# A change to a kernel

A Trainium2 kernel in Tile for eight cores. Each change is traced through the code before it is run; then its result is given, and at the end why.

## The inputs

From the reference program:

~~~python
D_MODEL = 1024
BATCH = 1
SEQ = 512
DEPTH = 2
N_META = 16
BLOCK_Q = 128
MIX_WIDTH = D_MODEL // 2
V_HEAD_DIM = 64
MLA_HEADS = MIX_WIDTH // V_HEAD_DIM
QK_NOPE_DIM = 64
QK_ROPE_DIM = 32
QK_HEAD_DIM = QK_NOPE_DIM + QK_ROPE_DIM
Q_LORA_RANK = 3 * D_MODEL // 8
KV_LORA_RANK = D_MODEL // 4
ROPE_BASE = 10000.0
CONV_WIDTH = MIX_WIDTH
CONV_K = 3
S5_WIDTH = MIX_WIDTH
S5_GROUP = 16
S5_GROUPS = S5_WIDTH // S5_GROUP
S5_STATE = 64
N_BRANCH = 3
D_FF = 128 * ((8 * D_MODEL // 3 + 127) // 128)
ALPHA = (2.0 * DEPTH) ** 0.25
BETA = (8.0 * DEPTH) ** -0.25
LN_EPS = 1e-5
RMS_EPS = 1e-6
IN_SPLITS = (Q_LORA_RANK, KV_LORA_RANK, QK_ROPE_DIM, CONV_WIDTH, CONV_WIDTH, CONV_WIDTH, S5_WIDTH, N_BRANCH * D_MODEL)
D_IN = sum(IN_SPLITS)
kernel_name = "hybrid_mla_shortconv_s5_deepnorm_macaron"
~~~

The reference program's inputs, by name, type and shape, before any split over the cores:

~~~text
x: bfloat16 [1, 512, 1024]
meta: bfloat16 [16, 1024]
ffn1_w_gate: bfloat16 [2, 1024, 2816]
ffn1_w_up: bfloat16 [2, 1024, 2816]
ffn1_w_down: bfloat16 [2, 2816, 1024]
ln1_g: bfloat16 [2, 1024]
ln1_b: bfloat16 [2, 1024]
w_in: bfloat16 [2, 1024, 5792]
mla_q_norm_g: bfloat16 [2, 384]
mla_w_uq: bfloat16 [2, 384, 768]
mla_kv_norm_g: bfloat16 [2, 256]
mla_w_ukv: bfloat16 [2, 256, 1024]
mla_w_o: bfloat16 [2, 512, 1024]
conv_w: bfloat16 [2, 3, 512]
conv_b: bfloat16 [2, 512]
conv_w_out: bfloat16 [2, 512, 1024]
s5_a_re: bfloat16 [2, 32, 64]
s5_a_im: bfloat16 [2, 32, 64]
s5_log_dt: bfloat16 [2, 32]
s5_b_re: bfloat16 [2, 32, 64, 16]
s5_b_im: bfloat16 [2, 32, 64, 16]
s5_c_re: bfloat16 [2, 32, 16, 64]
s5_c_im: bfloat16 [2, 32, 16, 64]
s5_d: bfloat16 [2, 32, 16]
s5_w_glu: bfloat16 [2, 512, 512]
s5_b_glu: bfloat16 [2, 512]
s5_w_out: bfloat16 [2, 512, 1024]
w_o: bfloat16 [2, 1024, 1024]
ln2_g: bfloat16 [2, 1024]
ln2_b: bfloat16 [2, 1024]
ffn2_w_gate: bfloat16 [2, 1024, 2816]
ffn2_w_up: bfloat16 [2, 1024, 2816]
ffn2_w_down: bfloat16 [2, 2816, 1024]
ln3_g: bfloat16 [2, 1024]
ln3_b: bfloat16 [2, 1024]
~~~

## The kernel

This version passes the check below. Parts that the changes do not touch are left out, as marked.

~~~python
import math
import numpy as np
import ml_dtypes
from concourse import mybir
import concourse.bass as bass
G = [list(range(8))]
ACT = mybir.ActivationFunctionType
OP = mybir.AluOpType
BF = mybir.dt.bfloat16
F32 = mybir.dt.float32
I32 = mybir.dt.int32
T, H, S, NT, F = 528, 264, 8, 33, 8
QB = 88
ALPHA = math.sqrt(2.0)
PI = math.pi
TURN = 6.283185
MAGIC = 1.5 * 2.0 ** 23
def input_shard_spec():
    a = ("core_a", "core_b", "hbm")
    col = (None, None, a)
    row = (None, a, None)
    return {
# ... lines 23 to 37 left out
    tq = np.ones((128, T), np.float32)
# ... lines 39 to 60 left out
def kernel(tc, ins, outs):
    nc = tc.nc
    V, A, P, PE, SP = nc.vector, nc.scalar, nc.gpsimd, nc.tensor, nc.sync
    from contextlib import ExitStack
    es = ExitStack()
    with es:
# ... lines 67 to 70 left out
        sp = es.enter_context(tc.sbuf_pool(name="sp", bufs=2))
        pp = es.enter_context(tc.psum_pool(name="pp", bufs=2))
        ps1 = es.enter_context(tc.psum_pool(name="ps1", bufs=4))
        def pair():
            return pp.tile([128, 2, 512], F32, name="pair", tag="pair")
        def single(shape=(128, 512), dt=F32):
            return ps1.tile(list(shape), dt, name="single", tag="single")
        k_id, k_cst, k_f32 = _consts()
        ident = cp.tile([128, 128], BF, name="ident")[:]
        SP.dma_start(out=ident, in_=nc.inline_tensor(k_id, name="kident")[:, :])
        cst = cp.tile([128, 128 + QB + 2], BF, name="cst")
        sel, mask, selr = cst[:, 0:128], cst[:, 128:128 + QB], cst[:, 128 + QB:130 + QB]
        tqd = cp.tile([128, T + 256], F32, name="tqd")
        tq, dup, identf = tqd[:, 0:T], tqd[:, T:T + 128], tqd[:, T + 128:T + 256]
        m8 = [cp.tile([128, 8, H], BF, name="m8%d" % h) for h in range(2)]
        xg = [[cp.tile([128, 8, H], BF, name="xg%d%d" % (h, i)) for i in range(2)] for h in range(2)]
        rv = [cp.tile([128, 8, H], BF, name="rv%d" % h) for h in range(2)]
        cg = [cp.tile([128, 6, H], BF, name="cg%d" % h) for h in range(2)]
        eb = [cp.tile([128, 16, H], BF, name="eb%d" % h) for h in range(2)]
# ... lines 90 to 99 left out
        def nxt():
            nsem[0] += 1
            return cc.sems[nsem[0] - 1]
        def reduce_scatter(h, i):
            s = nxt()
            inc = cc.remote_dma_broadcast_einops(rv[h][:], m8[h][:], remote_sem=s,
                                                 rearrange="R p S f -> S p R f")
            cc.wait_inc(s, inc, acquire=[rv[h][:]])
        def gather(dst, src, pat, **sizes):
            s = nxt()
            inc = cc.remote_dma_broadcast_einops(dst, src, remote_sem=s, repeat=pat, sizes=sizes or None)
            cc.wait_inc(s, inc, acquire=[dst])
        def tmp2(tag):
            t = sp.tile([128, 2, 2, H], BF, name="t" + tag, tag=tag, bufs=1)
            return t[:].rearrange("p a b t -> p (a b t)")
        def tmp3(tag):
            t = sp.tile([128, 3, H], F32, name="t" + tag, tag=tag, bufs=1)
            return t[:].rearrange("p a t -> p (a t)").bitcast(BF)[:, 0:1024]
# ... lines 118 to 123 left out
        def load_block(i):
            t0, n, r = blocks[i]
            src = ins["meta"][:, :] if r is None else ins["x"][0, r:r + n, :]
            SP.dma_start(out=xr[i][0:n, :], in_=src)
# ... lines 128 to 131 left out
        W = [dict(), dict()]
        gates = cp.tile([1, 64], BF, name="gates")
        hist = []
        def paced(out, in_):
            if len(hist) > 1:
                n = len(hist)
                SP.dma_start(out=gates[0:1, n % 64:n % 64 + 1], in_=hist[-2])
            SP.dma_start(out=out, in_=in_)
            v = out[0:1] if len(out.shape) == 2 else out[0:1, 0]
            hist.append(v[0:1, 0:1])
        def load_ffn_paced(l, nm):
            alloc_ffn(l, nm)
            wg, wu, wd = W[l][nm]
            for t, n in ((wg, "_w_gate"), (wu, "_w_up")):
                src = ins[nm + n][l].rearrange("(k p) c -> p k c", p=128)
                for k in range(0, 8, 4):
                    paced(t[:, k:k + 4], src[:, k:k + 4])
            d = ins[nm + "_w_down"][l]
            for k in range(2):
                paced(wd[:, k], d[128 * k:128 * k + 128])
            paced(wd[0:96, 2], d[256:352])
        def alloc_ffn(l, nm):
            wg = ffp.tile([128, 8, 352], BF, name="wg", tag="wg")
            wu = ffp.tile([128, 8, 352], BF, name="wu", tag="wu")
            wd = ffp.tile([128, 3, 1024], BF, name="wd", tag="wd")
            W[l][nm] = (wg, wu, wd)
        def load_gate(l, nm):
            alloc_ffn(l, nm)
            SP.dma_start(out=W[l][nm][0][:], in_=ins[nm + "_w_gate"][l].rearrange("(k p) c -> p k c", p=128))
        def load_up(l, nm):
            SP.dma_start(out=W[l][nm][1][:], in_=ins[nm + "_w_up"][l].rearrange("(k p) c -> p k c", p=128))
        def load_ffn(l, nm):
            load_gate(l, nm)
            load_up(l, nm)
        def load_down(l, nm):
            wd = W[l][nm][2]
            d = ins[nm + "_w_down"][l]
            SP.dma_start(out=wd[:, 0:2, :], in_=d[0:256].rearrange("(k p) c -> p k c", p=128))
            SP.dma_start(out=wd[0:96, 2, :], in_=d[256:352])
        def load_win(l):
            w = wp.tile([128, 8, 768], BF, name="win", tag="win")
            src = ins["w_in"][l].rearrange("(k p) c -> p k c", p=128)
            P.memset(w[:, :, 80:96], 0.0)
            paced(w[:, :, 0:48], src[:, :, bass.ds(pid * 48, 48)])
            paced(w[:, :, 48:80], src[:, :, bass.ds(pid * 32 + 384, 32)])
            paced(w[:, :, 96:128], src[:, :, 640:672])
            for j, off in enumerate((672 + 512, 672 + 1536, 672, 672 + 1024)):
                paced(w[:, :, 128 + 64 * j:192 + 64 * j],
                             src[:, :, bass.ds(pid * 64 + off, 64)])
            for i in range(3):
                paced(w[:, :, 384 + 128 * i:512 + 128 * i],
                             src[:, :, bass.ds(pid * 128 + 2720 + 1024 * i, 128)])
            W[l]["in"] = w
        def prep_mix(l):
            uq = W[l]["uq"]
            P.tensor_scalar(uq[:, :, 96:112], uq[:, :, 80:96], -1.0, 0.0, OP.mult, OP.add)
            P.tensor_copy(uq[:, :, 112:128], uq[:, :, 64:80])
        def load_mix(l):
            d = W[l]
            uq = wp.tile([128, 3, 128], BF, name="uq", tag="uq")
            wkv = wp.tile([128, 2, 128], BF, name="wkv", tag="wkv")
            wout = wp.tile([128, 3, 4, 128], BF, name="wout", tag="wout")
            glu = wp.tile([128, 4, 128], BF, name="glu", tag="glu")
            wo = wp.tile([128, 1024], BF, name="wo", tag="wo")
            def rows(dst, name, k):
                src = ins[name][l].rearrange("(r k j) c -> k r j c", r=8, k=k)
                for i in range(k):
                    SP.dma_start(out=dst[:, i], in_=src[i])
# ... lines 200 to 208 left out
        lnraw = cp.tile([96, 128], BF, name="lnraw")
        prm = cp.tile([128, 3, 4], BF, name="prm")
        braw = cp.tile([128, 2, 4, 16], BF, name="braw")
        craw = cp.tile([128, 2, 2, 64], BF, name="craw")
        sm = cp.tile([128, 2, 8], BF, name="sm")
# ... lines 214 to 230 left out
        cw = cp.tile([64, 6], BF, name="cw")
        SP.dma_start(out=cw[:], in_=ins["conv_w"].rearrange("l k c -> c (l k)"))
        SP.dma_start(out=sm[0:64, :, 3:4], in_=ins["conv_b"].rearrange("l c -> c l").unsqueeze(2))
        SP.dma_start(out=sm[64:128, :, 4:5], in_=ins["s5_b_glu"].rearrange("l c -> c l").unsqueeze(2))
        SP.dma_start(out=sm[64:128, :, 5:6], in_=ins["s5_d"].rearrange("l g h -> (g h) l").unsqueeze(2))
        SP.dma_start(out=sm[0:48, :, 6:7], in_=ins["mla_q_norm_g"].rearrange("l c -> c l").unsqueeze(2))
        SP.dma_start(out=sm[48:80, :, 6:7], in_=ins["mla_kv_norm_g"].rearrange("l c -> c l").unsqueeze(2))
        load_win(0)
        SP.dma_start(out=cst[:], in_=nc.inline_tensor(k_cst, name="kcst")[:, :])
# ... lines 240 to 243 left out
        def transpose_block(i):
            t0, n, r = blocks[i]
            h, t0 = divmod(t0, H)
            ps = single((128, 8, 128), BF)
            for f in range(8):
                PE.transpose(ps[:, f, 0:n], xr[i][0:n, f * 128:f * 128 + 128], idn[i])
            (V.tensor_copy if i % 2 else A.copy)(xg[h][1][:, :, t0:t0 + n], ps[:, :, 0:n])
        for i in (1, 0, 2):
            transpose_block(i)
        xown = [None, None]
        def own0(h):
            xo = xp.tile([128, 8, NT], F32, name="xr%d" % h, tag="xr%d" % h)
            V.tensor_copy(xo[:], xg[h][1][:, :, bass.ds(pidv * NT, NT)])
            xown[h] = xo
        ones = cp.tile([128, 128], BF, name="ones")
        P.memset(ones[:], 1.0 / 1024)
        lnp = cp.tile([128, 6, 2, 8], BF, name="lnp")
        lnE = cp.tile([128, 6, 2, 8, NT], BF, name="lnE")
        def prep_ln():
            ps = single((128, 1024), BF)
            PE.transpose(ps[:, 0:96], lnraw[:, :], ident[0:96, 0:96])
            V.tensor_copy(lnp[:].rearrange("p a l f -> p (a l f)"), ps[:, 0:96])
            for a in range(6):
                P.tensor_copy(lnE[:, a].rearrange("p l f t -> p (l f) t"),
                              lnp[:, a].rearrange("p l f -> p (l f)").unsqueeze(2).broadcast_to([128, 16, NT]))
        smf = cp.tile([128, 2, 8], F32, name="smf")
        tabC = cp.tile([128, 4, T], BF, name="tabC")
        tabS = cp.tile([128, 4, T], BF, name="tabS")
        mag = cp.tile([128, 4], F32, name="mag")
        BT = cp.tile([128, 8, 128], BF, name="BT")
        CT = cp.tile([128, 8, 128], BF, name="CT")
        CTn = cp.tile([128, 4, 128], BF, name="CTn")
        Dm = cp.tile([128, 2, 128], BF, name="Dm")
        bgl = cp.tile([128, 2], F32, name="bgl")
        th = cp.tile([128, 4], F32, name="th")
        posi, pos = tmp2("z1").bitcast(I32), tmp2("z0").bitcast(F32)
        def phases(l):
            if l == 0:
                P.iota(posi, pattern=[[1, T]], base=0, channel_multiplier=0)
                P.tensor_copy(pos, posi)
            E = P if l else V
            ars = []
            for j, tag in enumerate(("pr", "qr", "bs", "z1")):
                i, ph = 2 * l + j // 2, (0.25, 0.0)[j % 2]
                ar = tmp2(tag).bitcast(F32)
                if l:
                    an = tabS[:, 2:4].rearrange("p a t -> p (a t)").bitcast(F32)
                else:
                    an = sp.tile([128, 3, H], F32, name="an", tag="gt1", bufs=1)[:].rearrange("p a t -> p (a t)")[:, 0:T]
                E.tensor_scalar(ar, pos, th[:, i:i + 1], ph, OP.mult, OP.add)
                E.tensor_scalar(an, ar, MAGIC, -MAGIC, OP.add, OP.add)
                E.tensor_sub(ar, ar, an)
                ars.append(ar)
            return ars
        def tables(l, ars):
            for j, ar in enumerate(ars):
                A.activation((tabC, tabS)[j % 2][:, 2 * l + j // 2, :], ar, ACT.Sin, scale=TURN)
        def transpose8(src, dst):
            ps = single((128, 8, 128), BF)
            sv = src.rearrange("p l t c x -> p (l t c) x")
            for i in range(8):
                PE.transpose(ps[:, i, :], sv[:, i, :], ident)
            V.tensor_copy(dst[:], ps[:])
        def prep_small():
            P.tensor_copy(smf[:], sm[:])
            P.tensor_copy(smf[0:64, :, 0:3], cw[:].rearrange("p (l k) -> p l k", l=2))
            P.tensor_scalar(bgl[:], smf[:, :, 4], 0.5, 0.0, OP.mult, OP.add)
            for l in range(2):
                P.tensor_scalar(Dm[:, l], ident, smf[:, l, 5:6], 0.0, OP.mult, OP.add)
        def prep_s5():
            pf = cp.tile([128, 3, 4], F32, name="pf")
            V.tensor_copy(pf[:], prm[:])
            are, aim = pf[:, 0, :], pf[:, 1, :]
            def t4(nm):
                return cp.tile([128, 4], F32, name=nm)
# ... lines 319 to 324 left out
            nn = cp.tile([128, 2, 4], F32, name="nn")
            V.tensor_scalar(th[:], th[:], 1 / (2 * PI), None, OP.mult)
            V.tensor_scalar(nn[:, 0], th[:], MAGIC, -MAGIC, OP.add, OP.add)
            V.tensor_sub(th[:], th[:], nn[:, 0])
            sc = cp.tile([128, 2, 4], F32, name="sc")
            V.tensor_scalar(sc[:, 0], th[:], 0.25, None, OP.add)
            V.tensor_copy(sc[:, 1], th[:])
            V.tensor_scalar(nn[:], sc[:], MAGIC, -MAGIC, OP.add, OP.add)
            V.tensor_sub(sc[:], sc[:], nn[:])
            yield
            ars = phases(0)
            yield
            A.activation(sc[:], sc[:], ACT.Sin, scale=TURN)
            tables(0, ars)
            yield
            X = tmp3("gt0").rearrange("p (l t c x) -> p l t c x", l=2, t=2, c=2)
            Y = tmp3("gt1").rearrange("p (l t c x) -> p l t c x", l=2, t=2, c=2)
# ... lines 342 to 362 left out
            b1 = cp.tile([128, 4, 16], F32, name="b1")
            b2 = cp.tile([128, 4, 16], F32, name="b2")
            bb = cp.tile([128, 2, 2, 2, 16], F32, name="bb")
# ... lines 366 to 382 left out
            mk = cp.tile([128, 4], F32, name="mk")
# ... lines 384 to 394 left out
            def __init__(self, h):
                self.h = h
            def rhs(self, f):
                return xg[self.h][1][:, f]
            def out(self, ap):
                return ap
        class XG:
            def __init__(self, t):
                self.t = t
            def rhs(self, f):
                return self.t[:, :, f * NT:f * NT + NT]
            def out(self, ap):
                return ap.rearrange("p (s t) -> p s t", s=8)
        xcur = [X0(0), X0(1)]
        xlow = [None, None]
        def evac_rows(h, mm, scale, on_dve=False):
            for j in range(4):
                ps = pair()
                for i in range(2):
                    mm(2 * j + i, ps[:, i, 0:H])
                o = m8[h][:].rearrange("p s (f t) -> p f s t", f=8)[:, 2 * j:2 * j + 2]
                src = ps[:, :, 0:H].rearrange("p f (s t) -> p f s t", s=8)
                if on_dve:
                    for i in range(2):
                        V.tensor_scalar(o[:, i], src[:, i], scale, None, OP.mult)
                else:
                    A.activation(o, src, ACT.Copy, scale=scale)
                yield
        def ffn(l, nm, h, ri, on_dve=False):
            wg, wu, wd = W[l][nm]
            x = xcur[h]
            hs = sp.tile([128, 3, H], BF, name="hs", tag="hs")
            for m in range(3):
                n = 128 if m < 2 else 96
                pg, pu = single(), single()
                t = sp.tile([128, H], F32, name="ft", tag="ft")
                for ps, w in ((pg, wg), (pu, wu)):
                    for f in range(8):
                        PE.matmul(x.out(ps[0:n, 0:H]), w[:, f, m * 128:m * 128 + n], x.rhs(f),
                                  start=f == 0, stop=f == 7)
                    if ps is pg:
                        A.activation(t[0:n], ps[0:n, 0:H], ACT.Tanh, scale=0.5)
                        yield
                V.scalar_tensor_tensor(t[0:n], t[0:n], 1.0, pg[0:n, 0:H], OP.add, OP.mult)
                V.tensor_mul(hs[0:n, m], t[0:n], pu[0:n, 0:H])
                yield
            def mm(f, out):
                for k in range(3):
                    n = 128 if k < 2 else 96
                    PE.matmul(out, wd[0:n, k, f * 128:f * 128 + 128], hs[0:n, k],
                              start=k == 0, stop=k == 2)
            yield from evac_rows(h, mm, 0.25, on_dve)
            reduce_scatter(h, ri)
        def rsqrt(v, n, p, tag):
            yi = sp.tile([128, n], I32, name="rq" + tag, tag="rq" + tag)
            y = yi[0:p].bitcast(F32)
            V.tensor_scalar(yi[0:p], v.bitcast(I32), 1, None, OP.logical_shift_right)
            V.tensor_scalar(yi[0:p], yi[0:p], -1.0, 1597463007.0, OP.mult, OP.add)
            t = sp.tile([128, n], F32, name="rt" + tag, tag="rt" + tag)
            V.tensor_mul(t[0:p], y, v)
            V.tensor_mul(t[0:p], t[0:p], y)
            V.scalar_tensor_tensor(t[0:p], t[0:p], -10.0 / 3.0, t[0:p], OP.add, OP.mult)
            V.scalar_tensor_tensor(y, t[0:p], 5.0, y, OP.add, OP.mult)
            return y
        def layer_norm(l, i, h, last=False):
            pz = single()
            for r in range(8):
                PE.matmul(pz[:, 0:H], ident, rv[h][:, r], start=r == 0, stop=r == 7)
            z = sp.tile([128, 8, NT], F32, name="lnz", tag="lnz")
            V.scalar_tensor_tensor(z[:].rearrange("p f t -> p (f t)"), xown[h][:].rearrange("p f t -> p (f t)"),
                                   ALPHA, pz[:, 0:H], OP.mult, OP.add)
            zz = sp.tile([128, 8, 2, NT], BF, name="zz", tag="zz")
            A.activation(zz[:, :, 1], z[:], ACT.Square)
            V.tensor_copy(zz[:, :, 0], z[:])
            yield
            ps = single()
            for f in range(8):
                PE.matmul(ps[:, 0:2 * NT], ones[:], zz[:, f].rearrange("p a t -> p (a t)"), start=f == 0, stop=f == 7)
            ms = sp.tile([128, NT], F32, name="lnm", tag="lnm")
            A.activation(ms[:], ps[:, 0:NT], ACT.Square)
            mb = ps[:, 0:NT].unsqueeze(1).broadcast_to([128, 8, NT])
            V.tensor_sub(z[:], z[:], mb)
            vr = sp.tile([128, NT], F32, name="lnv", tag="lnv")
            V.scalar_tensor_tensor(vr[:], ps[:, NT:2 * NT], 1e-5, ms[:], OP.add, OP.subtract)
            vr = rsqrt(vr[:], NT, 128, "ln")
            V.scalar_tensor_tensor(z[:], z[:], 0.375, vr.unsqueeze(1).broadcast_to([128, 8, NT]), OP.mult, OP.mult)
            yield
            xo = sp.tile([128, 8, NT], BF, name="xo", tag="xo")
            xf = xp.tile([128, 8, NT], F32, name="xr%d" % h, tag="xr%d" % h)
            V.tensor_mul(z[:], z[:], lnE[:, 2 * i, l])
            bE = lnE[:, 2 * i + 1, l]
            if i == 0:
                V.tensor_add(xf[:], z[:], bE)
                V.tensor_copy(xo[:], xf[:])
            else:
                V.tensor_add(xo[:], z[:], bE)
            xown[h] = xf
            if last:
                ps = single((128, 8, 128), BF)
                for f in range(8):
                    PE.transpose(ps[0:NT, f, :], xo[:, f, :], ident)
                xt = m8[h][0:NT].rearrange("p s f -> p (s f)")[:, 0:1024]
                V.tensor_copy(xt, ps[0:NT].rearrange("p f c -> p (f c)"))
                store(h, xt)
                return
            dst = xg[h][(l * 3 + i) % 2]
            gather(dst[:], xo[:].rearrange("p f t -> p (f t)"), "R p f -> S p R f")
            xcur[h] = XG(dst)
            if i:
                P.tensor_add(xf[:], z[:], bE)
            if i == 0:
                xl = sp.tile([128, 8, NT], BF, name="xl", tag="xl", bufs=1)
                V.tensor_sub(xl[:], xf[:], xo[:])
                low = xg[h][(l * 3 + i + 1) % 2]
                gather(low[:], xl[:].rearrange("p f t -> p (f t)"), "R p f -> S p R f")
                xlow[h] = XG(low)
        L = [dict(), dict()]
        def proj_tile(l, h, c0, out, fine=False):
            xs = [xcur[h], xlow[h]] if fine else [xcur[h]]
            for i, x in enumerate(xs):
                for f in range(8):
                    PE.matmul(x.out(out), W[l]["in"][:, f, c0:c0 + 128], x.rhs(f),
                              start=i + f == 0, stop=i == len(xs) - 1 and f == 7)
        def proj_a(l, h):
            d = L[h]
            ps = single()
            proj_tile(l, h, 0, ps[:, 0:H], fine=True)
            kc = d["kc"] = kcs[h]
            hs = slice(H * h, H * h + H)
            V.tensor_mul(kc[0:32], ps[96:128, 0:H], tqd[64:96, hs])
            V.tensor_mul(kc[32:64], ps[96:128, 0:H], tqd[96:128, hs])
            sq = sp.tile([128, H], BF, name="csq", tag="csq")
            A.activation(sq[0:80], ps[0:80, 0:H], ACT.Square)
            yield
            PE.matmul(ps[:, 0:H], sel[0:80], sq[0:80], start=False, stop=True, skip_group_check=True)
            cs = sp.tile([128, H], BF, name="cs", tag="cs")
            A.activation(cs[0:96], ps[0:96, 0:H], ACT.Copy, scale=smf[0:96, l, 6:7])
            gather(cg[h][:], cs[0:96], "R (k j) t -> S (R j) k t", k=6, j=16)
        def proj_b(l, h):
            d = L[h]
            p1 = single()
            proj_tile(l, h, 128, p1[:, 0:H], fine=True)
            bu = sp.tile([128, H], BF, name="bu%d" % h, tag="bu%d" % h, bufs=1)
            A.copy(bu[64:128], p1[64:128, 0:H])
            b32 = sp.tile([64, H], F32, name="b32", tag="b32", bufs=1)
            A.copy(b32[:], p1[0:64, 0:H])
            d["bu"] = bu
            yield
            p2 = single()
            proj_tile(l, h, 256, p2[:, 0:H], fine=True)
            xb = sp.tile([128, H], F32, name="xb", tag="xb")
            A.copy(xb[64:128], p2[0:64, 0:H])
            V.tensor_mul(uc[:, 2 + H * h:2 + H * h + H], p2[64:128, 0:H], xb[64:128])
            yield
            e2 = sp.tile([128, H], BF, name="e2", tag="e2")
            d["e2"] = e2
            y = sp.tile([64, H], F32, name="cy", tag="cy", bufs=1)
            y2 = sp.tile([64, H], F32, name="cy2", tag="cy2", bufs=1)
# ... lines 553 to 557 left out
            P.tensor_add(y[:], y[:], y2[:])
            P.tensor_mul(e2[0:64], y[:], b32[:])
            yield
            bs = sp.tile([128, 2, 2, H], BF, name="bs", tag="bs", bufs=1)
            for t in range(2):
                ps = pair()
                for c in range(2):
                    PE.matmul(ps[:, c, 0:H], BT[64:128, (l * 2 + t) * 2 + c, :], bu[64:128], start=True, stop=True)
                A.copy(bs[:, t], ps[:, :, 0:H])
            hs = slice(H * h, H * h + H)
            cb = tabC[:, 2 * l:2 * l + 2, hs].unsqueeze(2).broadcast_to([128, 2, 2, H])
            sb_ = tabS[:, 2 * l:2 * l + 2, hs].unsqueeze(2).broadcast_to([128, 2, 2, H])
            d["cb"], d["sb"] = cb, sb_
            pr = sp.tile([128, 2, 2, H], BF, name="pr", tag="pr", bufs=1)
            qr = sp.tile([128, 2, 2, H], BF, name="qr", tag="qr", bufs=1)
            for t in range(2):
                V.tensor_mul(pr[:, t], bs[:, t], cb[:, t])
                V.tensor_mul(qr[:, t], bs[:, t], sb_[:, t])
            V.tensor_add(bs[:, :, 0], pr[:, :, 0], qr[:, :, 1])
            V.tensor_sub(bs[:, :, 1], pr[:, :, 1], qr[:, :, 0])
            z = sp.tile([128, 2, 2, H], BF, name="z%d" % h, tag="z%d" % h, bufs=1)
            zp = L[0].get("z") if h else None
            d["z"] = z
            yield
            for t in range(2):
                if t:
                    yield
                for c in range(2):
                    V.tensor_tensor_scan(z[:, t, c], mag[:, 2 * l + t:2 * l + t + 1].broadcast_to([128, H]),
                                         bs[:, t, c],
                                         zp[:, t, c, H - 1:H] if h else 0.0, OP.mult, OP.add)
        def proj_c(l, h):
            d = L[h]
            gt = sp.tile([128, 3, H], F32, name="gt%d" % h, tag="gt%d" % h, bufs=1)
            for i in range(3):
                ps = single()
                proj_tile(l, h, 384 + 128 * i, ps[:, 0:H])
                A.activation(gt[:, i], ps[:, 0:H], ACT.Tanh, scale=0.5)
                d["gt"] = gt
                yield
        def s5_y(l, h):
            d = L[h]
            z = d["z"]
            pr = sp.tile([128, 2, 2, H], BF, name="pr2", tag="pr", bufs=1)
            qr = sp.tile([128, 2, 2, H], BF, name="qr2", tag="qr", bufs=1)
            for t in range(2):
                V.tensor_mul(pr[:, t], z[:, t], d["cb"][:, t])
                V.tensor_mul(qr[:, t], z[:, t], d["sb"][:, t])
            ps = single()
            y = ps[:, 0:H]
            PE.matmul(y, Dm[64:128, l], d["bu"][64:128], start=True, stop=False)
            for t in range(2):
                i = (l * 2 + t) * 2
                PE.matmul(y, CT[:, i], pr[:, t, 0], start=False, stop=False)
                PE.matmul(y, CT[:, i + 1], pr[:, t, 1], start=False, stop=False)
                PE.matmul(y, CTn[:, i // 2], qr[:, t, 1], start=False, stop=False)
                PE.matmul(y, CT[:, i + 1], qr[:, t, 0], start=False, stop=t == 1)
            r = slice(64, 128)
            sq = sp.tile([128, H], F32, name="gsq", tag="gsq", bufs=1)
            A.activation(sq[r], ps[r, 0:H], ACT.Square)
# ... lines 618 to 620 left out
            th = sp.tile([128, H], BF, name="gth", tag="gth")
            A.activation(th[r], sq[r], ACT.Tanh, scale=math.sqrt(2 / PI))
            yield
            V.scalar_tensor_tensor(d["e2"][r], th[r], 1.0, ps[r, 0:H], OP.add, OP.mult)
            gather(e2g[h], d["e2"][:], "R (k j) t -> S (R j) k t", k=8, j=16)
        def glu(l, h):
            d = L[h]
            ps = single()
            for k in range(4):
                PE.matmul(ps[:, 0:H], W[l]["glu"][:, k], e2g[h][:, 4 + k], start=k == 0, stop=k == 3)
            r = slice(64, 128)
            th = sp.tile([128, H], BF, name="uth", tag="gth")
            A.activation(th[r], ps[r, 0:H], ACT.Tanh, scale=0.25, bias=bgl[r, l:l + 1])
            e3 = sp.tile([128, H], BF, name="e3", tag="e3")
            V.scalar_tensor_tensor(e3[r], th[r], 1.0, d["e2"][r], OP.add, OP.mult)
            gather(e3g[h], e3[r], "R (k j) t -> S (R j) k t", k=4, j=16)
        def attn(l, h):
            d = L[h]
            c = cg[h]
            hs = slice(H * h, H * h + H)
            st = single()
            for b in range(3):
                PE.matmul(st[0:QB, 2 * b:2 * b + 2], c[:, 5, b * QB:b * QB + QB], selr, start=True, stop=True)
            v6 = sp.tile([128, 6], F32, name="v6", tag="v6")
            sv = st[0:QB, 0:6].rearrange("p (b a) -> p a b", a=2)
            V.tensor_scalar(v6[0:QB, 0:3], sv[:, 1], 1.0 / 256, 1e-6, OP.mult, OP.add)
            V.tensor_scalar(v6[0:QB, 3:6], sv[:, 0], 1.0 / 384, 1e-6, OP.mult, OP.add)
            rs = rsqrt(v6[0:QB], 6, QB, "at")
            V.tensor_scalar(rs[:, 0:3], rs[:, 0:3], 0.375, None, OP.mult)
            V.tensor_scalar(rs[:, 3:6], rs[:, 3:6], 0.375 * 96 ** -0.5, None, OP.mult)
            ps = single()
            for b in range(3):
                for k in range(2):
                    PE.matmul(ps[0:QB, b * 128:b * 128 + 128], c[:, 3 + k, b * QB:b * QB + QB], W[l]["wkv"][:, k],
                              start=k == 0, stop=k == 1)
            kt = kts[h]
            for b in range(3):
                V.tensor_scalar(kt[0:QB, b, 0:64], ps[0:QB, b * 128:b * 128 + 64], rs[:, b:b + 1], None, OP.mult)
                A.activation(vh[0:QB, 3 * h + b, 0:64], ps[0:QB, b * 128 + 64:b * 128 + 128], ACT.Copy, scale=rs[:, b:b + 1])
            ps = single()
            for k in range(3):
                PE.matmul(ps[:, 0:H], W[l]["uq"][:, k], c[:, k], start=k == 0, stop=k == 2)
            qf = sp.tile([128, H], F32, name="qf", tag="qf", bufs=1)
            V.tensor_mul(qf[:], ps[:, 0:H], tq[:, hs])
            qh = sp.tile([128, H], BF, name="qh", tag="qh")
            A.copy(qh[:], qf[:])
            ql = sp.tile([128, H], BF, name="ql", tag="ql")
            V.tensor_sub(ql[:], qf[:], qh[:])
            yield
            ps = single()
            PE.matmul(ps[:, 0:H], dup, d["kc"][:], start=True, stop=False)
            for b in range(3):
                PE.matmul(ps[:, b * QB:b * QB + QB], kt[0:QB, b], identf[0:QB, 0:QB], start=False, stop=b == 2)
            A.copy(kh[:, hs], ps[:, 0:H])
            V.tensor_sub(kl[:, hs], ps[:, 0:H], kh[:, hs])
            ot = sp.tile([64, H], BF, name="ot", tag="ot")
            yield
            pts = []
            def norm(qb):
                mx, pt, nk = pts[qb]
                V.reciprocal(mx[0:QB, 3:4], mx[0:QB, 2:3])
                V.tensor_scalar(pt[0:QB, 0:nk], pt[0:QB, 0:nk], mx[0:QB, 3:4], None, OP.mult)
            for qb in range(3):
                gb = 3 * h + qb
                nk = (gb + 1) * QB
                sf = pair()[:].rearrange("p a b -> p (a b)") if nk > 512 else single()[:]
                qs = qh[:, qb * QB:qb * QB + QB]
                lo = min(nk - QB, 512)
                segs = [(0, nk - QB), (nk - QB, nk)]
                base = nk - QB
                doff = base if nk <= 512 else 512
                qsl = ql[:, qb * QB:qb * QB + QB]
                for a, b in ((qs, kh), (qs, kl), (qsl, kh)):
                    if base:
                        PE.matmul(sf[0:QB, 0:base], a, b[:, 0:base], start=a is qs and b is kh,
                                  stop=a is qsl, skip_group_check=True)
                    PE.matmul(sf[0:QB, doff:doff + QB], a, b[:, base:nk],
                              start=a is qs and b is kh and (base == 0 or doff == 512), stop=False, skip_group_check=True)
                PE.matmul(sf[0:QB, doff:doff + QB], ident[0:QB, 0:QB], mask[0:QB], start=False, stop=True, skip_group_check=True)
                mx = sp.tile([128, 4], F32, name="mx", tag="mx")
                pt = sp.tile([128, 6 * QB], BF, name="pt", tag="pt", bufs=3)
                rq = rs[:, 3 + qb:4 + qb]
                if nk <= 512:
                    V.reduce_max(mx[0:QB, 0:1], sf[0:QB, 0:nk], axis=mybir.AxisListType.X)
                    V.tensor_scalar(mx[0:QB, 1:2], mx[0:QB, 0:1], rq, -1.0, OP.mult, OP.mult)
                    A.activation(pt[0:QB, 0:nk], sf[0:QB, 0:nk], ACT.Exp, bias=mx[0:QB, 1:2], scale=rq,
                                 accum_out=mx[0:QB, 2:3])
                else:
                    V.reduce_max(mx[0:QB, 0:1], sf[0:QB, 0:base], axis=mybir.AxisListType.X)
                    V.reduce_max(mx[0:QB, 1:2], sf[0:QB, doff:doff + QB], axis=mybir.AxisListType.X)
# ... lines 711 to 722 left out
            def tr(qb):
                mx, pt, nk = pts[qb]
                tp = single((128, 6 * QB), BF)
                for b in range(3 * h + qb + 1):
                    PE.transpose(tp[0:QB, b * QB:b * QB + QB], pt[0:QB, b * QB:b * QB + QB], ident[0:QB, 0:QB])
                pT = sp.tile([128, 6 * QB], BF, name="pT", tag="pT")
                A.copy(pT[0:QB, 0:nk], tp[0:QB, 0:nk])
                tcs.append(pT)
            def pv(qb):
                op = single()
                gb = 3 * h + qb
                for b in range(gb + 1):
                    PE.matmul(op[:, 0:QB], vh[0:QB, b, :], tcs[qb][0:QB, b * QB:b * QB + QB], start=b == 0, stop=b == gb)
                A.copy(ot[:, qb * QB:qb * QB + QB], op[0:64, 0:QB])
# ... lines 737 to 747 left out
        def mix(l, h):
# ... lines 749 to 751 left out
            for i, src in ((1, e2g[h]), (0, e4g[h]), (2, e3g[h])):
# ... lines 753 to 755 left out
                m = sp.tile([128, H], F32, name="mm", tag="mm", bufs=3)
# ... lines 757 to 759 left out
            mx = sp.tile([128, H], BF, name="mx", tag="mixb")
            V.scalar_tensor_tensor(mx[:], acc[2][:], 0.25, acc[0][:], OP.mult, OP.add)
            yield
            def mm(f, out):
                PE.matmul(out, W[l]["wo"][:, f * 128:f * 128 + 128], mx[:], start=True, stop=True)
            yield from evac_rows(h, mm, 0.5)
            reduce_scatter(h, 1)
        uc = cp.tile([64, T + 2], F32, name="uc")
        kh = cp.tile([128, T], BF, name="kh")
        kl = cp.tile([128, T], BF, name="kl")
        vh = cp.tile([128, 6, 128], BF, name="vh")
# ... lines 771 to 773 left out
        for h in range(2):
            k = cp.tile([128, H], F32, name="kc%d" % h)
            P.memset(k[64:128], 0.0)
            kcs.append(k)
            k = cp.tile([128, 3, 128], F32, name="kt%d" % h)
            P.memset(k[:, :, 64:128], 0.0)
            kts.append(k)
        def store(h, xt):
            gather(fin[h], xt, "R t (a f) -> S (a t) R f", a=2)
            o = outs[0][0]
            for a in range(2):
                cs = slice(a * 512, a * 512 + 512)
                src = fin[h][a * NT:a * NT + NT]
                if h:
                    SP.dma_start(out=o[248:512, cs].rearrange("(r t) c -> t r c", r=8), in_=src)
                else:
                    SP.dma_start(out=o[0:17, cs], in_=src[16:NT, 0])
                    SP.dma_start(out=o[17:248, cs].rearrange("(r t) c -> t r c", r=7), in_=src[:, 1:8])
        def run(*gens):
            for g in gens:
                for _ in g or ():
                    pass
        def step(g, n=1):
            for _ in range(n):
                next(g, None)
        def weave(main, side, at):
            i = 0
            for _ in main:
                i += 1
                if i in at:
                    step(side)
            run(side)
        def once(f, *a):
            f(*a)
            return
            yield
        def _wr(n, f):
            def g(*a, **k):
                nm = '%s%s' % (n, str(a[:3]).replace(' ', ''))
                print('MARK B %s x %s' % (nm, nc.get_next_instruction_name()))
                r = f(*a, **k)
                print('MARK E %s x %s' % (nm, nc.get_next_instruction_name()))
                if hasattr(r, '__next__'):
                    def h():
                        i = 0
                        while True:
                            i += 1
                            print('MARK B %s.%d x %s' % (nm, i, nc.get_next_instruction_name()))
                            try:
                                next(r)
                            except StopIteration:
                                print('MARK E %s.%d x %s' % (nm, i, nc.get_next_instruction_name()))
                                return
                            print('MARK E %s.%d x %s' % (nm, i, nc.get_next_instruction_name()))
                            yield
                    return h()
                return r
            return g
# ... lines 832 to 838 left out
        glu = _wr('glu', glu)
        mix = _wr('mix', mix)
        es.enter_context(tc.manual_schedule())
        def ffn_ln(f, n):
            step(f, 2)
            step(n)
            step(f)
            step(n)
            step(f)
            step(n)
            run(n, f)
        es.enter_context(tc.manual_schedule())
        sp5 = prep_s5()
        a = ffn(0, "ffn1", 0, 0)
        step(a, 2)
        step(sp5)
        step(a, 2)
        step(sp5)
        step(a, 2)
        for i in range(3, 6):
            transpose_block(i)
        own0(1)
        step(sp5)
        run(a)
        prep_ln()
        step(sp5)
        step(sp5)
        ars = phases(1)
        step(sp5, 2)
        b = ffn(0, "ffn1", 1, 0)
        lnA = layer_norm(0, 0, 0)
        step(b, 4)
        step(lnA)
        step(b)
        step(lnA)
        step(b)
        run(lnA, b)
        tables(1, ars)
        run(sp5)
        prep_small()
        prep_mix(0)
        load_ffn_paced(1, "ffn1")
        for l in range(2):
            if l:
                ffn_ln(ffn(l, "ffn1", 0, 0), layer_norm(0, 2, 1))
                ffn_ln(ffn(l, "ffn1", 1, 0), layer_norm(l, 0, 0))
            cA, aA, bA, lnB = proj_c(l, 0), proj_a(l, 0), proj_b(l, 0), layer_norm(l, 0, 1)
            cB, aB, bB = proj_c(l, 1), proj_a(l, 1), proj_b(l, 1)
            atA, atB = attn(l, 0), attn(l, 1)
            sA, sB = s5_y(l, 0), s5_y(l, 1)
            mA, mB = mix(l, 0), mix(l, 1)
            step(cA, 2)
            step(lnB)
            step(aA)
            step(lnB)
            run(aA)
            step(bA)
            run(lnB)
            step(bA)
            step(cA)
            step(atA)
            step(bA, 2)
            step(cB)
            step(atA)
            step(cB)
            step(bA)
            step(atA)
            step(aB)
            step(atA)
            step(bA)
            step(atA)
            run(aB)
            step(bB)
            step(atA)
            step(sA)
            step(atA)
            step(bB)
            step(sA)
            step(atA)
            step(sA)
            step(cB)
            run(atA)
            if l == 0:
                load_win(1)
            step(atB)
            step(bB, 2)
            step(atB)
            glu(l, 0)
            step(bB)
            step(atB, 2)
            step(bB)
            step(atB)
            step(sB)
            step(mA)
            step(atB)
            run(mA)
            step(sB)
            step(atB)
            step(sB)
            step(atB)
            run(atB)
            lnA = layer_norm(l, 1, 0)
            step(lnA)
            glu(l, 1)
            run(lnA)
            run(mB)
            if l == 0:
                load_mix(1)
            ffn_ln(ffn(l, "ffn2", 0, 2), layer_norm(l, 1, 1))
            ffn_ln(ffn(l, "ffn2", 1, 2), layer_norm(l, 2, 0, last=l == 1))
            if l == 0:
                load_ffn_paced(1, "ffn2")
                prep_mix(1)
        run(layer_norm(1, 2, 1, last=True))
~~~

## The check

Each version is built for the chip and then run in the instruction-level simulator with its race detector on. The run must end, and the outputs must be finite and agree with the reference within bounds. A version can fail by a data race, a semaphore race, a deadlock, NaN or inf, wrong values, a read of memory that it has not written, or a refusal by the build. The simulator fills memory that was never written with NaN and refuses most reads of bytes that still belong to an earlier tile. Tile gives a tile its slot at its first write; tiles of one tag take their slots in the order in which the code first writes them, while other ready work may be reordered; a deadlock over slots is found when the kernel is built. The race detector takes semaphore waits and drains, with what follows from them, as order. Queue order serves between TensorE's matmuls and transposes, except in the row-tile case below; on another engine it does not order a compute instruction's write after an earlier compute instruction's read, whatever the distance. It also counts as data races, when nothing orders them, two engines on one PSUM bank and 32-partition quadrant, reads included; two matmuls from different row tiles of one tiling mode into one bank and quadrant; and two Pool instructions in which different Q7 cores both read or both write the same 16 partitions, the cores being counted from each operand's start partition. A wait on an engine's compute instruction covers its earlier compute instructions. Most reads of SBUF or PSUM bytes last written under another tensor's name are refused, padding included.

## Change 1, to the kernel above

~~~diff
--- before.py
+++ after.py
@@ -264,7 +264,7 @@
             PE.transpose(ps[:, 0:96], lnraw[:, :], ident[0:96, 0:96])
             V.tensor_copy(lnp[:].rearrange("p a l f -> p (a l f)"), ps[:, 0:96])
             for a in range(6):
-                P.tensor_copy(lnE[:, a].rearrange("p l f t -> p (l f) t"),
+                V.tensor_copy(lnE[:, a].rearrange("p l f t -> p (l f) t"),
                               lnp[:, a].rearrange("p l f -> p (l f)").unsqueeze(2).broadcast_to([128, 16, NT]))
         smf = cp.tile([128, 2, 8], F32, name="smf")
         tabC = cp.tile([128, 4, T], BF, name="tabC")
@@ -281,15 +281,14 @@
             if l == 0:
                 P.iota(posi, pattern=[[1, T]], base=0, channel_multiplier=0)
                 P.tensor_copy(pos, posi)
-            E = P if l else V
             ars = []
             for j, tag in enumerate(("pr", "qr", "bs", "z1")):
                 i, ph = 2 * l + j // 2, (0.25, 0.0)[j % 2]
                 ar = tmp2(tag).bitcast(F32)
-                if l:
-                    an = tabS[:, 2:4].rearrange("p a t -> p (a t)").bitcast(F32)
-                else:
-                    an = sp.tile([128, 3, H], F32, name="an", tag="gt1", bufs=1)[:].rearrange("p a t -> p (a t)")[:, 0:T]
+                an = tabS[:, 2:4].rearrange("p a t -> p (a t)").bitcast(F32)
+                if j > 1:
+                    an = tabC[:, 2:4].rearrange("p a t -> p (a t)").bitcast(F32)
+                E = P if j > 1 else V
                 E.tensor_scalar(ar, pos, th[:, i:i + 1], ph, OP.mult, OP.add)
                 E.tensor_scalar(an, ar, MAGIC, -MAGIC, OP.add, OP.add)
                 E.tensor_sub(ar, ar, an)
@@ -436,6 +435,7 @@
                         A.activation(t[0:n], ps[0:n, 0:H], ACT.Tanh, scale=0.5)
                         yield
                 V.scalar_tensor_tensor(t[0:n], t[0:n], 1.0, pg[0:n, 0:H], OP.add, OP.mult)
+                yield
                 V.tensor_mul(hs[0:n, m], t[0:n], pu[0:n, 0:H])
                 yield
             def mm(f, out):
@@ -448,12 +448,17 @@
         def rsqrt(v, n, p, tag):
             yi = sp.tile([128, n], I32, name="rq" + tag, tag="rq" + tag)
             y = yi[0:p].bitcast(F32)
+            t = sp.tile([128, n], F32, name="rt" + tag, tag="rt" + tag)
             V.tensor_scalar(yi[0:p], v.bitcast(I32), 1, None, OP.logical_shift_right)
+            yield
             V.tensor_scalar(yi[0:p], yi[0:p], -1.0, 1597463007.0, OP.mult, OP.add)
-            t = sp.tile([128, n], F32, name="rt" + tag, tag="rt" + tag)
+            yield
             V.tensor_mul(t[0:p], y, v)
+            yield
             V.tensor_mul(t[0:p], t[0:p], y)
+            yield
             V.scalar_tensor_tensor(t[0:p], t[0:p], -10.0 / 3.0, t[0:p], OP.add, OP.mult)
+            yield
             V.scalar_tensor_tensor(y, t[0:p], 5.0, y, OP.add, OP.mult)
             return y
         def layer_norm(l, i, h, last=False):
@@ -465,7 +470,7 @@
                                    ALPHA, pz[:, 0:H], OP.mult, OP.add)
             zz = sp.tile([128, 8, 2, NT], BF, name="zz", tag="zz")
             A.activation(zz[:, :, 1], z[:], ACT.Square)
-            V.tensor_copy(zz[:, :, 0], z[:])
+            P.tensor_copy(zz[:, :, 0], z[:])
             yield
             ps = single()
             for f in range(8):
@@ -476,18 +481,15 @@
             V.tensor_sub(z[:], z[:], mb)
             vr = sp.tile([128, NT], F32, name="lnv", tag="lnv")
             V.scalar_tensor_tensor(vr[:], ps[:, NT:2 * NT], 1e-5, ms[:], OP.add, OP.subtract)
-            vr = rsqrt(vr[:], NT, 128, "ln")
+            yield
+            vr = yield from rsqrt(vr[:], NT, 128, "ln")
             V.scalar_tensor_tensor(z[:], z[:], 0.375, vr.unsqueeze(1).broadcast_to([128, 8, NT]), OP.mult, OP.mult)
             yield
             xo = sp.tile([128, 8, NT], BF, name="xo", tag="xo")
             xf = xp.tile([128, 8, NT], F32, name="xr%d" % h, tag="xr%d" % h)
             V.tensor_mul(z[:], z[:], lnE[:, 2 * i, l])
             bE = lnE[:, 2 * i + 1, l]
-            if i == 0:
-                V.tensor_add(xf[:], z[:], bE)
-                V.tensor_copy(xo[:], xf[:])
-            else:
-                V.tensor_add(xo[:], z[:], bE)
+            V.tensor_add(xo[:], z[:], bE)
             xown[h] = xf
             if last:
                 ps = single((128, 8, 128), BF)
@@ -500,11 +502,10 @@
             dst = xg[h][(l * 3 + i) % 2]
             gather(dst[:], xo[:].rearrange("p f t -> p (f t)"), "R p f -> S p R f")
             xcur[h] = XG(dst)
-            if i:
-                P.tensor_add(xf[:], z[:], bE)
+            P.tensor_add(xf[:], z[:], bE)
             if i == 0:
                 xl = sp.tile([128, 8, NT], BF, name="xl", tag="xl", bufs=1)
-                V.tensor_sub(xl[:], xf[:], xo[:])
+                P.tensor_sub(xl[:], xf[:], xo[:])
                 low = xg[h][(l * 3 + i + 1) % 2]
                 gather(low[:], xl[:].rearrange("p f t -> p (f t)"), "R p f -> S p R f")
                 xlow[h] = XG(low)
@@ -540,6 +541,28 @@
             A.copy(b32[:], p1[0:64, 0:H])
             d["bu"] = bu
             yield
+            bs = sp.tile([128, 2, 2, H], BF, name="bs", tag="bs", bufs=1)
+            for t in range(2):
+                ps = pair()
+                for c in range(2):
+                    PE.matmul(ps[:, c, 0:H], BT[64:128, (l * 2 + t) * 2 + c, :], bu[64:128], start=True, stop=True)
+                A.copy(bs[:, t], ps[:, :, 0:H])
+            yield
+            hs = slice(H * h, H * h + H)
+            cb = tabC[:, 2 * l:2 * l + 2, hs].unsqueeze(2).broadcast_to([128, 2, 2, H])
+            sb_ = tabS[:, 2 * l:2 * l + 2, hs].unsqueeze(2).broadcast_to([128, 2, 2, H])
+            d["cb"], d["sb"] = cb, sb_
+            pr = sp.tile([128, 2, 2, H], BF, name="pr", tag="pr", bufs=1)
+            qr = sp.tile([128, 2, 2, H], BF, name="qr", tag="qr", bufs=1)
+            for t in range(2):
+                V.tensor_mul(pr[:, t], bs[:, t], cb[:, t])
+                yield
+                V.tensor_mul(qr[:, t], bs[:, t], sb_[:, t])
+                yield
+            V.tensor_add(bs[:, :, 0], pr[:, :, 0], qr[:, :, 1])
+            yield
+            V.tensor_sub(bs[:, :, 1], pr[:, :, 1], qr[:, :, 0])
+            yield
             p2 = single()
             proj_tile(l, h, 256, p2[:, 0:H], fine=True)
             xb = sp.tile([128, H], F32, name="xb", tag="xb")
@@ -558,27 +581,9 @@
             P.tensor_add(y[:], y[:], y2[:])
             P.tensor_mul(e2[0:64], y[:], b32[:])
             yield
-            bs = sp.tile([128, 2, 2, H], BF, name="bs", tag="bs", bufs=1)
-            for t in range(2):
-                ps = pair()
-                for c in range(2):
-                    PE.matmul(ps[:, c, 0:H], BT[64:128, (l * 2 + t) * 2 + c, :], bu[64:128], start=True, stop=True)
-                A.copy(bs[:, t], ps[:, :, 0:H])
-            hs = slice(H * h, H * h + H)
-            cb = tabC[:, 2 * l:2 * l + 2, hs].unsqueeze(2).broadcast_to([128, 2, 2, H])
-            sb_ = tabS[:, 2 * l:2 * l + 2, hs].unsqueeze(2).broadcast_to([128, 2, 2, H])
-            d["cb"], d["sb"] = cb, sb_
-            pr = sp.tile([128, 2, 2, H], BF, name="pr", tag="pr", bufs=1)
-            qr = sp.tile([128, 2, 2, H], BF, name="qr", tag="qr", bufs=1)
-            for t in range(2):
-                V.tensor_mul(pr[:, t], bs[:, t], cb[:, t])
-                V.tensor_mul(qr[:, t], bs[:, t], sb_[:, t])
-            V.tensor_add(bs[:, :, 0], pr[:, :, 0], qr[:, :, 1])
-            V.tensor_sub(bs[:, :, 1], pr[:, :, 1], qr[:, :, 0])
             z = sp.tile([128, 2, 2, H], BF, name="z%d" % h, tag="z%d" % h, bufs=1)
             zp = L[0].get("z") if h else None
             d["z"] = z
-            yield
             for t in range(2):
                 if t:
                     yield
@@ -641,27 +646,28 @@
             st = single()
             for b in range(3):
                 PE.matmul(st[0:QB, 2 * b:2 * b + 2], c[:, 5, b * QB:b * QB + QB], selr, start=True, stop=True)
+            pk = single()
+            for b in range(3):
+                for k in range(2):
+                    PE.matmul(pk[0:QB, b * 128:b * 128 + 128], c[:, 3 + k, b * QB:b * QB + QB], W[l]["wkv"][:, k],
+                              start=k == 0, stop=k == 1)
+            pq = single()
+            for k in range(3):
+                PE.matmul(pq[:, 0:H], W[l]["uq"][:, k], c[:, k], start=k == 0, stop=k == 2)
             v6 = sp.tile([128, 6], F32, name="v6", tag="v6")
             sv = st[0:QB, 0:6].rearrange("p (b a) -> p a b", a=2)
             V.tensor_scalar(v6[0:QB, 0:3], sv[:, 1], 1.0 / 256, 1e-6, OP.mult, OP.add)
             V.tensor_scalar(v6[0:QB, 3:6], sv[:, 0], 1.0 / 384, 1e-6, OP.mult, OP.add)
-            rs = rsqrt(v6[0:QB], 6, QB, "at")
+            yield
+            rs = yield from rsqrt(v6[0:QB], 6, QB, "at")
             V.tensor_scalar(rs[:, 0:3], rs[:, 0:3], 0.375, None, OP.mult)
             V.tensor_scalar(rs[:, 3:6], rs[:, 3:6], 0.375 * 96 ** -0.5, None, OP.mult)
-            ps = single()
-            for b in range(3):
-                for k in range(2):
-                    PE.matmul(ps[0:QB, b * 128:b * 128 + 128], c[:, 3 + k, b * QB:b * QB + QB], W[l]["wkv"][:, k],
-                              start=k == 0, stop=k == 1)
             kt = kts[h]
             for b in range(3):
-                V.tensor_scalar(kt[0:QB, b, 0:64], ps[0:QB, b * 128:b * 128 + 64], rs[:, b:b + 1], None, OP.mult)
-                A.activation(vh[0:QB, 3 * h + b, 0:64], ps[0:QB, b * 128 + 64:b * 128 + 128], ACT.Copy, scale=rs[:, b:b + 1])
-            ps = single()
-            for k in range(3):
-                PE.matmul(ps[:, 0:H], W[l]["uq"][:, k], c[:, k], start=k == 0, stop=k == 2)
+                V.tensor_scalar(kt[0:QB, b, 0:64], pk[0:QB, b * 128:b * 128 + 64], rs[:, b:b + 1], None, OP.mult)
+                A.activation(vh[0:QB, 3 * h + b, 0:64], pk[0:QB, b * 128 + 64:b * 128 + 128], ACT.Copy, scale=rs[:, b:b + 1])
             qf = sp.tile([128, H], F32, name="qf", tag="qf", bufs=1)
-            V.tensor_mul(qf[:], ps[:, 0:H], tq[:, hs])
+            V.tensor_mul(qf[:], pq[:, 0:H], tq[:, hs])
             qh = sp.tile([128, H], BF, name="qh", tag="qh")
             A.copy(qh[:], qf[:])
             ql = sp.tile([128, H], BF, name="ql", tag="ql")
@@ -839,22 +845,29 @@
         glu = _wr('glu', glu)
         mix = _wr('mix', mix)
         es.enter_context(tc.manual_schedule())
+        def zipped(a, b, n):
+            for _ in range(n):
+                step(a)
+                step(b)
         def ffn_ln(f, n):
-            step(f, 2)
+            step(f, 3)
             step(n)
             step(f)
             step(n)
             step(f)
-            step(n)
+            step(n, 3)
+            step(f)
+            step(n, 3)
+            step(f, 3)
             run(n, f)
         es.enter_context(tc.manual_schedule())
         sp5 = prep_s5()
         a = ffn(0, "ffn1", 0, 0)
-        step(a, 2)
+        step(a, 3)
         step(sp5)
-        step(a, 2)
+        step(a, 3)
         step(sp5)
-        step(a, 2)
+        step(a, 3)
         for i in range(3, 6):
             transpose_block(i)
         own0(1)
@@ -863,16 +876,11 @@
         prep_ln()
         step(sp5)
         step(sp5)
-        ars = phases(1)
         step(sp5, 2)
         b = ffn(0, "ffn1", 1, 0)
         lnA = layer_norm(0, 0, 0)
-        step(b, 4)
-        step(lnA)
-        step(b)
-        step(lnA)
-        step(b)
-        run(lnA, b)
+        ffn_ln(b, lnA)
+        ars = phases(1)
         tables(1, ars)
         run(sp5)
         prep_small()
@@ -892,12 +900,15 @@
             step(aA)
             step(lnB)
             run(aA)
+            step(lnB, 7)
             step(bA)
             run(lnB)
             step(bA)
+            step(atA)
+            zipped(atA, bA, 6)
+            step(bA)
             step(cA)
-            step(atA)
-            step(bA, 2)
+            step(bA)
             step(cB)
             step(atA)
             step(cB)
@@ -916,20 +927,22 @@
             step(sA)
             step(atA)
             step(sA)
+            run(atA)
+            step(atB)
+            zipped(atB, bB, 6)
+            step(bB)
             step(cB)
-            run(atA)
             if l == 0:
                 load_win(1)
             step(atB)
-            step(bB, 2)
-            step(atB)
+            step(bB)
             glu(l, 0)
             step(bB)
             step(atB, 2)
             step(bB)
             step(atB)
+            step(mA)
             step(sB)
-            step(mA)
             step(atB)
             run(mA)
             step(sB)
~~~

### Trace

1. Hunks, in order.
 - `prep_ln`: the six broadcasts into `lnE` go from Pool to VectorE.
 - `phases`: scratch `an` leaves tag `gt1` for `tabS[:, 2:4]` (j = 0, 1) or `tabC[:, 2:4]` (j = 2, 3). `E` is VectorE for j < 2 and Pool for j > 1, in both layers.
 - `ffn`: a yield between the `scalar_tensor_tensor` and the `hs` product.
 - `rsqrt`: becomes a generator with five yields; `t` is allocated earlier.
 - `layer_norm`: `zz[:, :, 0]` by Pool, one yield plus `yield from`, `xo` always from `z + bE`, `xf` and `xl` by Pool.
 - `proj_b`: the `bs`/`pr`/`qr` rotation moves ahead of `p2`, split by yields.
 - `attn`: `pk` and `pq` (tag `single`) are filled beside `st`, before `rsqrt`.
 - Driver: `zipped`, new step counts, `phases(1)` later, `step(lnB, 7)`, `load_win(1)` after a moved `step(cB)`, `mA` ahead of `sB`.

2. `lnE`: does VectorE take these operands? The input is a bf16 SBUF view with a zero step in its last dim, the output bf16 SBUF, both from partition 0. `lnp` is written by the VectorE copy just above, and Tile tracks that read after write. Legal.

3. `phases` sizes. `tabS` is [128, 4, 528] bf16; rows 2:4 are 1056 bf16, which is 528 fp32 = T, starting at byte 2112, a multiple of 4. `ar` is 2·2·264 bf16 = 528 fp32. The shapes agree.
 Does the scratch destroy table data? `tables(0)` writes rows 0 and 1 only. `tables(1)` writes rows 2 and 3 after `phases(1)` has read its last `an`, since `tables(1, ars)` follows `ars = phases(1)`. Rows 2:4 are read as tables only by layer 1. No loss.

4. Does moving `phases(1)` past `step(sp5, 2)` and `ffn_ln(b, lnA)` lose its inputs? It reads `pos` (tag `z0`, one slot) and `th`. The next printed write to a `z0` tile is the scan in `proj_b(0, 0)`, later. The `ar` tags `pr`, `qr`, `bs`, `z1` held layer 0's phases, last read by `tables(0, ars)` in the fourth step of `sp5`, long past. Parts of `prep_s5` are left out; the printed temporaries after that are `gt0` and `gt1`. `Y` in `gt1` now merely has no predecessor `an`.
 Pool operands: `tensor_scalar` with the pointer `th[:, i:i + 1]`, all SBUF, all from partition 0, so each Q7 core keeps its own 16 partitions.

5. `layer_norm` values. Before, `xo` was the bf16 copy of `xf = z + bE`; now `V.tensor_add(xo[:], z[:], bE)` rounds the same sum and `P.tensor_add(xf[:], z[:], bE)` keeps it in fp32. `xl = xf - xo` is therefore the same residue. `xf` is written before `P.tensor_sub(xl[:], xf[:], xo[:])`, and its next reader is the following `layer_norm` of that half. With `last` set it is written by nobody, and nobody reads it.
 No new Pool operand is in PSUM: `z`, `zz`, `xf`, `xo`, `xl`, `bE` are SBUF. The Trainium skill's PSUM page bars GpSimd from PSUM, and the PSUM reads (`mb`, `ps[:, NT:2 * NT]`) stay on VectorE. The ACT and Pool writes into `zz` go to different elements.

6. Does Pool work between two gathers make a wait cycle? For i = 0 the order is gather of `xo`, `xf`, `xl`, gather of `xl`. Each core sends its `xo` before it can wait for the others, and the `xl` send needs only local results. All cores run one program, so even if Pool held the first wait, every send that satisfies it comes before it. The count and order of `nxt()` calls stay: `proj_a`'s gather of half 0, then the two of `lnB`.

7. Return values of the new generators. `vr = yield from rsqrt(...)` needs the generator's return. `_wr` would drop it, as its `h()` ends with a bare `return`. Is `rsqrt` wrapped? Lines 832 to 838 are left out. Apart from `mix`, wrapped on a printed line, and `prep_s5`, the printed functions on which the driver steps are `ffn`, `layer_norm`, `proj_a`, `proj_b`, `proj_c`, `s5_y`, `attn`, seven for seven lines; no printed line wraps `rsqrt`.

8. Step counts. `layer_norm`: n1 (z, zz), n2 (statistics), n3 to n7 (`rsqrt`), n8 (scale), n9 (rest). `lnB` takes n1, n2, then `step(lnB, 7)` is n3 to n9, so `xcur[1]` and `xlow[1]` exist before `aB` and `bB`.
 `attn`: a1 (st, pk, pq, v6), a2 to a7 (`rsqrt`, then kt, vh, qf, ql), as `zipped(..., 6)` supplies. Later steps match the old ones.
 `proj_b`: b1 p1, b2 bs, b3 to b8 rotation, b9 p2, b10 conv, b11 and b12 scans. Old driver calls total six, agreeing with no hidden yield in 553 to 557. New `bA`: 1, 2, zip 3–8, 9, 10, 11, 12; `bB` likewise, ending before `step(sB)`.

9. Single-slot tags under the fixed order. `bs`: `bA`'s is last read at b12; `bB` writes its own at b2, after `sA`'s first step, which follows b12. `pr`/`qr`: `sA` writes and reads them in its first step; `bB` writes at b3, later; `sB` comes after `bB`'s b12. `b32`: `bA` reads at b10, before `bB` b1. `z0`: read by `sA` and by `bB`'s scan initial, rewritten in layer 1. `e2` (two slots): half 0's is set at b10, before `sA`'s gather. `xl` (one slot): the halves follow each other. No old tile is needed after its successor's first write.

10. PSUM slots: `single` has four. At a1 st, pk and pq are written; st is dead by the yield. During a2 to a7 only `bA` b3–b8 or `bB` b3–b8 run, with no PSUM tile. In `ffn_ln`, pg is live beside n2's `ps`, and pu beside n3 to n5, which hold none. `sA`'s `ps` spans its steps beside `atA`'s short singles. `pair`: b2 takes two and `A.copy` empties them; `atB`'s own pair (nk = 528) comes after `bB` b2. Four and two suffice.
 Inside pk, each `start=k == 0` clears the bank's bits, yet block b is complete before block b + 1 starts, so nothing still accumulating is lost.

11. `ffn`: nine steps, then the evacuation. `ffn_ln` issues 3 + 1 + 1 + 1 + 3 = 9. `t` (two slots) lives across one yield; n steps use other tags. The first section's three `step(a, 3)` match.

12. `load_win(1)` writes tag `win`. Are all layer-0 readers ahead? `bB` b9 and the third `cB` step are both printed before it, and b10 to b12 do not read `W[l]["in"]`. Closed.

13. `mA` before `sB`: `mix(0, 0)` reads `e2g[0]`, `e3g[0]`, `e4g[0]`, from `sA`, `glu(l, 0)` and `atA`, all earlier; parts of `mix` are left out. Remote buffers: peers overwrite `xg`, `rv` and `cg` only after data that this core sends following its reads; the moved `pk`/`pq` reads of `cg` come sooner, not later.

14. No fault is found. The riskiest new access is `phases(1)` reading `pos` after more of `prep_s5` has run, closed on the printed lines by `z0` being next written at the scan; next is pk and pq held over six steps, closed by b3–b8 allocating no PSUM. The forecast is a pass, with residual doubt for the left-out parts of `prep_s5`.

Verdict before the run: it passes the check (chance of passing: 86 in 100).

### Result

The version passed the check.

## Why change 1 passed

A near version read memory that it had not written, or went out of bounds:

~~~text
concourse.bass_interp.WorkerFailure: Worker process crashed during simulation: 1 (exit code 1), 2 (exit code 1), 3 (exit code 1), 4 (exit code 1), 5 (exit code 1), 6 (exit code 1), 7 (exit code 1), 8 (exit code 1)
Worker 1 raised RuntimeError: Attempt to read data for sbuf tensor z0_1191 (id: 144) accessed memory that's potentially conflicting with
- tz0_293 (line 113, id: 56)
(The other workers' errors are in this exception's `raised`, and on stderr.)
~~~

From that version to this one:

~~~diff
--- before.py
+++ after.py
@@ -585,5 +585,4 @@
             zp = L[0].get("z") if h else None
             d["z"] = z
-            yield
             for t in range(2):
                 if t:
@@ -859,5 +858,5 @@
             step(n, 3)
             step(f)
-            step(n, 4)
+            step(n, 3)
             step(f, 3)
             run(n, f)
@@ -908,5 +907,4 @@
             step(atA)
             zipped(atA, bA, 6)
-            step(atA)
             step(bA)
             step(cA)
@@ -933,5 +931,4 @@
             step(atB)
             zipped(atB, bB, 6)
-            step(atB)
             step(bB)
             step(cB)
~~~

The place most likely to break is the hand-counted driving of `proj_b`, because `step` runs a fixed number of segments and nothing later drains `bA` or `bB`. With the change, `proj_b` has twelve segments: one for `p1`, one for `bs`, six for the rotation, one for `p2`, one for the convolution, two for the scans. The driver gives `bA` twelve: two, six in `zipped(atA, bA, 6)`, then four single steps. `bB` also gets twelve. Dropping the `yield` after `d["z"] = z` keeps it at twelve, so the `t = 1` scan is emitted before `s5_y` reads `z[:, t]`.

The near version keeps that `yield`: thirteen segments, twelve steps. The `t = 0` scan runs at the twelfth step and the `t = 1` scan is never emitted. The first step of `sA` then reads `z[:, 1]`, whose bytes were last written under `tz0`, the `tmp2("z0")` tile behind `pos`. The message names exactly `z0_1191` against `tz0_293`; it does not name the instruction, but the only other printed reader of half 0's `z[:, 1]`, the `t = 1` scan of `bB`, is not emitted either, so the read is the one in `s5_y`. The rule, from the stated check, is that most reads of bytes last written under another tensor's name are refused. The other differing lines only shift the order of attention and layer-norm steps.

On a chip. No chip run of this version is shown, and a pass in the simulator leaves that open.

The trace in hindsight. The forecast was right. Step 8 decided it: it counts twelve `proj_b` segments, with "b11 and b12 scans", against the driver's calls, and step 9 places the first `sA` step after b12. A recount gives the same twelve, and also nine layer-norm segments, nine `ffn` segments before evacuation and seven `attn` steps through `ql`. Step 11 miscounts once: `t` is written by the Tanh before the first yield of its `m` and last read after the second, so it lives across two yields, not one; each `m` has one `t` and the tag two slots, so nothing follows from it. Step 14 named `pos` as riskiest; the near run shows the sharper risk was the segment count. Step 4 and step 13 lean partly on left-out lines of `prep_s5` and `mix`, step 8 on no yield in the left-out part of `proj_b`, and step 7 on unseen wrapper lines. The pass settles those doubts for the simulator.

To carry over. When a change adds or moves yields in a generator that a driver advances by fixed counts, recount its segments against every call and check that its last write is emitted before the tile's first reader.
